# A change to a kernel

A Trainium2 kernel in raw Bass. Each change is traced through the code before it is run; then its result is given, and at the end why.

## The inputs

From the reference program:

~~~python
D_MODEL = 1024
BATCH = 1
SEQ = 512
DEPTH = 2
DEC_BATCH = 1
DEC_SEQ = 32
PAST_LEN = 1024
CHUNK = 64
KEY_BLOCK = 16
N_AB = (DEPTH + 1) // 2
N_C = DEPTH // 2
D_A = D_MODEL
P_A = 64
H_A = D_A // P_A
N_A = 128
G_A = 2
CONV_K = 4
CONV_DIM_A = D_A + 2 * G_A * N_A
H_B = 4
DK_B = D_MODEL // 2 // H_B
DV_B = D_MODEL // H_B
GLA_LOWRANK = 16
GLA_GATE_NORM = 16.0
HGRN_EXPAND = 128
H_C = D_MODEL // HGRN_EXPAND
DK_C = HGRN_EXPAND
DV_C = D_MODEL // H_C
D_C = H_C * DK_C
D_FF = 2816
EPS = 1e-6
TINY = 1e-30
IN_AB = D_A + CONV_DIM_A + H_A + 2 * H_B * DK_B + 2 * H_B * DV_B + GLA_LOWRANK
IN_C = 2 * D_C + 2 * H_C * DV_C
F32 = jnp.float32
kernel_name = 'hybrid_ssd_gla_hgrn2_macaron_stream'
~~~

The reference program's inputs, by name, type and shape:

~~~text
x_prompt: float32 [1, 512, 1024]
x_sample: float32 [1, 32, 1024]
state_ssm: float32 [1, 1, 16, 64, 128]
state_conv: float32 [1, 1, 3, 1536]
state_gla: float32 [1, 1, 4, 128, 256]
state_hgrn: float32 [1, 1, 8, 128, 128]
norm_ffn1: float32 [2, 1024]
ffn1_w_gu: float32 [2, 1024, 5632]
ffn1_w_down: float32 [2, 2816, 1024]
norm_mix: float32 [2, 1024]
ab_w_in: float32 [1, 1024, 5664]
ssm_conv_w: float32 [1, 4, 1536]
ssm_conv_b: float32 [1, 1536]
ssm_dt_bias: float32 [1, 16]
ssm_a_log: float32 [1, 16]
ssm_d: float32 [1, 16]
ssm_norm_w: float32 [1, 1024]
gla_w_gk: float32 [1, 16, 512]
gla_b_gk: float32 [1, 512]
gla_norm_w: float32 [1, 256]
ab_w_out: float32 [1, 2048, 1024]
c_w_in: float32 [1, 1024, 4096]
hgrn_lb_logits: float32 [1, 1024]
hgrn_norm_w: float32 [1, 128]
c_w_out: float32 [1, 1024, 1024]
norm_ffn2: float32 [2, 1024]
ffn2_w_gu: float32 [2, 1024, 5632]
ffn2_w_down: float32 [2, 2816, 1024]
norm_final: float32 [1024]
~~~

## The kernel

This version passes the check below. Parts that the changes do not touch are left out, as marked.

~~~python
from contextlib import ExitStack
import concourse.bass as bass
from concourse import mybir
F = mybir.dt.float32
FR = mybir.dt.float32r
I32 = mybir.dt.int32
ALU = mybir.AluOpType
ACT = mybir.ActivationFunctionType
ds = bass.ds
P = 128
D = 1024
KT = D // P
TP, TS = 512, 32
T = TP + TS
HT = T // 2
FRONT = 288
REST = T - FRONT
CH = 128
NC = TP // CH
TPAD = TP + CH
FF = 2816
FT = FF // P
GROUPS = [(0, 8), (8, 6), (14, 8)]
PLAIN = 4
PAIRS = FT - PLAIN
# ... lines 26 to 31 left out
CREDIT = 4
# ... lines 33 to 37 left out
NV = 143
# ... lines 39 to 45 left out
def dense_plan():
# ... lines 47 to 50 left out
    def ffn(tag):
        phase(f"{tag}_up", 2 * PLAIN, KT)
        for g, (_, nf) in enumerate(GROUPS):
            phase(f"{tag}_down{g}", KT, nf)
# ... lines 55 to 72 left out
def build(nc, a, o):
    phases, unit_rows = dense_plan()
    plan = {name: (u, n, k) for name, u, n, k in phases}
    with ExitStack() as ctx:
        def sem(name):
            return ctx.enter_context(nc.semaphore(name))
        def at(name, shape, offset, dt=F):
            return nc.alloc_sbuf_tensor_at(name, [P] + list(shape), dt, offset=offset)
# ... lines 81 to 91 left out
        V = at("V", [2, 4, 4 * P], w[0])
# ... lines 93 to 104 left out
        vec = place("vec", [NV], w)
        cst = place("cst", [36], w)
# ... lines 107 to 110 left out
        nvec = place("nvec", [48], w)
        free = w[0]
        w = [free]
# ... lines 114 to 120 left out
        w = [free]
        AB = place("AB", [2, 8, T], w, FR)
        AH, AL = AB[:, 0], AB[:, 1]
        late = w[0] + 2 * 7 * 4 * P * 4 - 9 * HT * 4
        WH, WL, WS = {}, {}, {}
        for b in (1, 0):
# ... lines 127 to 132 stand in the diff
        TG = place("TG", [2, T], w)
        AV = place("AV", [T], w)
        UR = place("UR", [HT], w)
        RT = place("RT", [T], w)
        US = place("US", [2, HT], w)
        YRS = place("YRS", [NC + 1], w)
        DH = at("DH", [HT], late)
        XN = at("XN", [HT], late + HT * 4)
        TF = at("TF", [3, HT], late + 2 * HT * 4)
        T3 = at("T3", [4, HT], late + 5 * HT * 4)
        YF = at("YF", [2, T], tg_at)
        yout = at("yout", [NC + 1, D], xt_at)
        assert (NC + 1) * D <= 2 * 4 * 3 * HT
        w = [free]
        DTG = place("DTG", [T], w)
        WGK = place("WGK", [512], w)
# ... lines 149 to 152 left out
        DTK = at("DTK", [7, NC + 1, HA], yh_at)
        ROWS = at("ROWS", [T], yh_at + T * 4)
        SQY = at("SQY", [2, T], yh_at + 4 * T * 4)
        yl_at = yh_at + KT * T * 4
        Y = at("Y", [KT, T], yl_at)
        BC = place("BC", [4, T], w)
        XX = place("XX", [2, T], w)
# ... lines 160 to 165 left out
        HIO = at("HIO", [KT, P], h0_at)
# ... lines 167 to 207 left out
        ON = place("ON", [KT, T], w)
        GG = place("GG", [2, T], w)
        GOB = at("GOB", [2, KT, T], GM["xl_at"], FR)
        GOH, GOL = GOB[:, 0], GOB[:, 1]
        assert GM["qw_at"] == GM["xl_at"] + KT * T * 4
        w = [free]
# ... lines 214 to 216 left out
        PD = ctx.enter_context(nc.psum_tensor("PD", [P, 4, 512], F))
        PM = ctx.enter_context(nc.psum_tensor("PM", [P, 4, 512], F))
        cum_rows = nc.dram_tensor("cum_rows", (HA, T), F, kind="Internal").ap()
# ... lines 220 to 225 left out
        def bank(s, which):
            if s % 2 == 0:
                return {"sum": PM[:, 0, 0:HT], "front": PM[:, 2, 0:HT], "rear": PM[:, 3, 0:HT]}[which]
            b = 2 * (1 - plan[FFNS[s // PAIRS][0] + "_down0"][0] % 2)
            return {"sum": PM[:, 1, 0:HT], "front": PD[:, b, 0:HT], "rear": PD[:, b + 1, 0:HT]}[which]
        def groups(f):
            out = []
            for g, (f0, nf) in enumerate(GROUPS):
                out.append((g, nf, [PAIRS * f + t - PLAIN for t in range(f0, f0 + nf) if t >= PLAIN]))
            return out
# ... lines 236 to 242 stand in the diff
        def part_at(s, part):
            order = ("plain", "diff", "sum") if first_two(s) else ("diff", "plain", "sum")
            return 3 * s + order.index(part) + 1
        def slot_of(s):
            t = PLAIN + s % PAIRS
            return t - max(f0 for f0, _ in GROUPS if f0 <= t)
        product_at = {}
        for f in range(len(FFNS)):
            for _, _, ss in groups(f):
                turns = [(ss[0], p) for p in (1, 5, 6, 2, 7)]
                for s in ss:
# ... lines 254 to 260 stand in the diff
            return s - 1 if s % PAIRS >= 2 else s - s % PAIRS
        def two(x):
            return x.rearrange("p (s t) -> p s t", s=2)
        def tile(x, m):
            return x[:, ds(m, 1), :].rearrange("p a t -> p (a t)")
        names = """hi_ready lo_ready unit_done pair_read consts_made early_psum early_vec x_psum h_ready
# ... lines 267 to 274 left out
            pair_high pair_low pair_sums product_done pair_copied c22_made parts_high parts_made""".split()
        S = {n: sem(n) for n in names}
        raw_landed = [sem(f"raw_landed{s}") for s in range(4)]
        x_landed = [sem(f"x_landed{s}") for s in range(5)]
        pair_landed = [sem(f"pair_landed{b}") for b in range(2)]
        y_stored = sem("y_stored")
        passed = {e: sem(f"waits_passed_{e}") for e in ("sp", "pe")}
        engines = {"sp": nc.sync, "act": nc.scalar, "dve": nc.vector, "pe": nc.tensor, "pool": nc.gpsimd}
# ... lines 283 to 297 left out
        def _(sp):
# ... lines 299 to 309 left out
            def first_loads():
                xp = a["x_prompt"].rearrange("b (c t) d -> t (b c) d", t=CH)
                gu = a["ffn1_w_gu"][0].rearrange("(k p) n -> p k n", p=P)
                def part(q):
                    sp.dma_start(xin[:, 0:NC, 2 * P * q:2 * P * q + 2 * P], xp[:, :, 2 * P * q:2 * P * q + 2 * P]).then_inc(x_landed[q], 16)
                def weight(b):
                    c = (b % 2) * FF + b // 2 * P
                    load(b, b, gu[:, :, c:c + P], KT).then_inc(raw_landed[b], 16)
# ... lines 318 to 334 left out
                weight(2)
                weight(3)
            def ffn(f, gu, down, start=0):
# ... lines 338 to 363 stand in the diff
            wy = a["ab_w_out"][0][0:D, :].rearrange("(k p) n -> p k n", p=P)
            wo = a["ab_w_out"][0][D:2 * D, :].rearrange("(k p) n -> p k n", p=P)
            cin = a["c_w_in"][0].rearrange("(k p) n -> p k n", p=P)
            cout = a["c_w_out"][0].rearrange("(k p) n -> p k n", p=P)
            first_loads()
            ffn(0, a["ffn1_w_gu"][0], a["ffn1_w_down"][0], 1)
# ... lines 370 to 415 left out
            for n, (dst, src) in enumerate(((o["ssm_p"], HIO), (o["ssm_s"], HSIO))):
                sp.wait_ge(S["hout_copied"], n + 1)
                for e in range(2):
                    sp.dma_start(dst.rearrange(ssm, e=2)[e * PA:(e + 1) * PA], src[e * PA:(e + 1) * PA, :, :]).then_inc(S["hout_stored"], 16)
# ... lines 420 to 439 left out
            for k, c in enumerate((0, 1, 2, NC)):
                sp.wait_ge(S["y_scaled"], k + 1)
                dst = o["y_p"][0, c * CH:(c + 1) * CH, :] if c < NC else o["y_s"][0]
                sp.dma_start(dst, yout[0:CH if c < NC else TS, c, :]).then_inc(y_stored, 16)
# ... lines 444 to 447 left out
        def _(pool):
            pool.sem_inc(S["lo_ready"], CREDIT)
# ... lines 450 to 488 left out
            pool.wait_ge(S["unit_done"], plan["ab_heads"][0] + CREDIT)
# ... lines 490 to 494 left out
        def _(act):
# ... lines 496 to 498 left out
            def hi(ps, i, k):
                hold("act", raw_landed[ps % 4], 16 * i + 16 * (ps // 4 + 1))
                if ps == plan["ab_small"][0]:
                    act.wait_ge(S["lowrank_landed"], 16)
                hold("act", S["unit_done"], 4 * i + (ps - 1 + CREDIT))
                A(whi[ps % 2][:, 0:k, :], raw[ps % 4][:, 0:k, :], ACT.Copy).then_inc(S["hi_ready"], 1)
            def run(name, evac, begun=False):
# ... lines 506 to 516 left out
                for b in range(min(4, n)):
                    ahead = u0 + 4 * i + b + 2
                    if ahead < len(unit_rows):
                        hi(ahead, 0, unit_rows[ahead])
                    evac(i, b)
            def x_high(e, m, turn, final=False):
                hold("act", S["h_ready"], turn + (e * KT + 1))
                if not final:
                    A(tile(XH, m), tile(H, m), ACT.Copy, scale=vec[:, ds(m + NORM_COL[e], 1)]).then_inc(S["xh_ready"], 1)
# ... lines 526 to 528 left out
            def x_out(e, m, turn, final=False):
                x_high(e, m, turn, final)
                x_square(e, m, turn)
            def rms(e, name=None):
# ... lines 533 to 536 left out
                if name:
                    hi(plan[name][0] + 2, 0, KT)
                act.wait_ge(S["ms_ready"], e)
                A(two(LR[:, :]), PM[:, 0:2, 0:HT], ACT.Ln, scale=1.0 / D, bias=eps[:, 0:1])
                act.drain()
                A(RS[:, :], LR[:, :], ACT.Exp, scale=-0.5).then_inc(S["rs_ready"], 1)
            def plain_hi(s):
                b = s % 2
# ... lines 545 to 551 stand in the diff
                A(WH[b][:, 3:5, :], WS[b][:, 0:2, :], ACT.Copy).then_inc(S["pair_high"], 1)
            def sum_hi(s):
                b = s % 2
                act.wait_ge(S["pair_sums"], 2 * s + 2)
                A(WH[b][:, 5:7, :], WS[b][:, 2:4, :], ACT.Copy).then_inc(S["pair_high"], 1)
            def p1_copy(s):
                act.wait_ge(S["product_done"], product_at[s, 1])
                if s >= 2:
                    act.wait_ge(S["act_made"], hidden_of(s - 2) + 1)
                A(bank(s, "sum"), bank(s, "front"), ACT.Copy).then_inc(S["pair_copied"], 1)
            def u2_copy(s):
                act.wait_ge(S["product_done"], product_at[s, 6])
                if s:
                    act.wait_ge(S["gate_scaled"], hidden_of(s - 1) + 1)
                A(US[:, 0, :], bank(s, "sum"), ACT.Copy).then_inc(S["pair_copied"], 1)
            def u3_copy(s):
                act.wait_ge(S["product_done"], product_at[s, 7])
                if s:
                    act.wait_ge(S["c22_made"], s)
                A(US[:, 1, :], bank(s, "sum"), ACT.Copy).then_inc(S["pair_copied"], 1)
# ... lines 572 to 577 left out
            def t_first(f, r):
                c = NORM_COL[FFNS[f][1]]
                act.wait_ge(S["parts_made"], 13 * f + 3 * r + 1)
                A(TF[:, 0, :], DH[:, :], ACT.Copy, scale=vec[:, c + r:c + r + 1])
                A(XN[:, :], H[:, r + 4, HT:T], ACT.Copy, scale=nvec[:, c + r + 4:c + r + 5])
                act.drain().then_inc(S["parts_high"], 1)
            def t_highs(f, r):
                act.wait_ge(S["parts_made"], 13 * f + 3 * r + 2)
                A(XT[:, 0, r, :, :], TF[:, :, :], ACT.Copy).then_inc(S["parts_high"], 1)
            def t3_highs(f):
                u0 = plan[FFNS[f][0] + "_up"][0]
                act.wait_ge(S["unit_done"], u0 + 2 * PLAIN + CREDIT)
# ... lines 590 to 596 stand in the diff
                silu_set()
                for b in range(n):
                    if 0 < b < n - 2:
# ... lines 600 to 623 stand in the diff
                        u3_copy(s)
                        if s > s0:
                            act_hi(hidden_of(s - 1), slot_of(s - 1))
                        if s < last:
                            p1_copy(s + 1)
# ... lines 629 to 639 stand in the diff
                    closing = g == len(GROUPS) - 1
                    if closing and final:
                        last_outs(f"{tag}_down{g}", e)
                        return
                    for j in range(KT):
# ... lines 645 to 655 stand in the diff
            def turned_out(m):
                act.wait_ge(S["yt_psum"], m + 1)
                A(yout[:, :, m * P:(m + 1) * P], PM[:, 2 * (m % 2):2 * (m % 2) + 2, :].rearrange("p s t -> p (s t)")[:, 0:5 * P]
                  .rearrange("p (c k) -> p c k", c=NC + 1), ACT.Copy).then_inc(S["yt_copied"], 1)
            def last_outs(name, e):
                u0, n, k = plan[name]
                logs_set()
                for m in range(n):
                    if u0 + m + 2 < len(unit_rows):
                        hi(u0 + m + 2, 0, k)
# ... lines 666 to 669 left out
                A(YRS[:, 0:NC], PD[:, 0, 0:NC], ACT.Ln, scale=1.0 / D, bias=eps[:, 0:1])
                A(YRS[0:TS, NC:NC + 1], PD[0:TS, 0, NC:NC + 1], ACT.Ln, scale=1.0 / D, bias=eps[0:TS, 0:1])
                turned_out(n - 1)
                act.drain()
                A(YRS[:, 0:NC], YRS[:, 0:NC], ACT.Exp, scale=-0.5)
                A(YRS[0:TS, NC:NC + 1], YRS[0:TS, NC:NC + 1], ACT.Exp, scale=-0.5)
                act.drain().then_inc(S["y_rs"], 1)
                act.wait_ge(S["y_rs"], 1)
                A(yout[:, 3, :], yout[:, 3, :], ACT.Copy, scale=YRS[:, 3:4]).then_inc(S["ya_scaled"], 1)
# ... lines 679 to 683 left out
            act.wait_ge(S["early_psum"], 1)
            A(vec[:, 0:16], PD[:, 2, 0:16], ACT.Copy)
            A(nvec[:, 0:16], PD[:, 2, 0:16], ACT.Copy, scale=-1.0)
            act.drain().then_inc(S["early_vec"], 1)
            def first_x(m):
                act.wait_ge(S["h_ready"], m + 1)
                A(XH[:, m, :], H[:, m, :], ACT.Copy, scale=vec[:, V_F1 + m:V_F1 + m + 1]).then_inc(S["xh_ready"], 1)
# ... lines 691 to 697 left out
            act.wait_ge(S["early_vec"], 1)
# ... lines 699 to 716 left out
            A(RCOL[:, :], SSQ[:, :], ACT.Ln, scale=1.0 / D, bias=eps[:, 0:1])
            act.drain()
            A(RCOL[:, :], RCOL[:, :], ACT.Exp, scale=-0.5).then_inc(S["early_vec"], 1)
# ... lines 720 to 731 stand in the diff
            ub, ux, uy = plan["ab_bc"][0], plan["ab_xz"][0], plan["ab_outy0"][0]
            X, E_, U, UM, EQ, LG, DTA = (DTK[:, n, :, :] for n in range(7))
            def dt_exps():
# ... lines 735 to 738 left out
                A(E_, E_, ACT.Exp, scale=-1.0)
# ... lines 740 to 744 left out
            def first_tap(k):
# ... lines 746 to 749 left out
                A(CV[k % 2][:, :], XE[k % 2][:, 0:T + 3], ACT.Identity, scale=vec[:, V_CW + CONV[k]:V_CW + CONV[k] + 1],
                  bias=vec[:, V_CB + CONV[k]:V_CB + CONV[k] + 1]).then_inc(S["first_tap"], 1)
            def conv_silu(k):
                dst = BC[:, k, :] if k < 4 else XX[:, k % 2, :]
                act.wait_ge(S["conv_ready"], k + 1)
                A(dst[:, 0:TP], CV[k % 2][:, 0:TP], ACT.Silu)
                A(dst[:, TP:T], CV[k % 2][:, TP + 3:T + 3], ACT.Silu).then_inc(S["xc_ready"], 1)
# ... lines 757 to 783 left out
            def decays(j):
                A(LM[:, :, :, :], LM[:, :, :, :], ACT.Exp, scale=-1.0).then_inc(S["lm_exp"], 1)
# ... lines 786 to 806 left out
            def y_rstd(g):
# ... lines 808 to 810 left out
                A(RY[:, :], RY[:, :], ACT.Exp, scale=-0.5).then_inc(S["y_rstd"], 1)
# ... lines 812 to 893 left out
            def heads(name, nh, m, g0, scale, t0):
# ... lines 895 to 905 left out
                def store_states(j):
                    dst = lambda which: o[state_name + which][0, 0][j:j + 1, :, :].rearrange("h k v -> k (h v)")
                    act.dma_start(dst("_p"), m["s"][:, NC - 1, :]).then_inc(S["sp_stored"], 16)
                    act.dma_start(dst("_s"), m["s"][:, NC, :]).then_inc(S["ss_stored"], 16)
# ... lines 910 to 941 left out
                def decay(j):
                    act.wait_ge(S["b_ready"], j + g0 + 1)
                    A(e1[:, :], bw[:, :], ACT.Exp, scale=scale).then_inc(S["e1_ready"], 1)
# ... lines 945 to 950 left out
                def exps(j, lo, up):
                    for n in range(lo, up):
                        act.wait_ge(S["tree_diff"], (LV - 2) * (j + g0) + (n + 1))
                        t = TP if n < 2 else T
                        A(m["xl"][:, n, 0:t], m["xl"][:, n, 0:t], ACT.Exp, scale=scale).then_inc(S["tree_exp"], 1)
# ... lines 956 to 960 left out
                def turned(j):
                    act.wait_ge(S["turned"], (nv + 1) * (j + 1) + t0)
                    for v in range(nv + 1):
                        if v < nv:
                            dst = m["vt"][:, :, v * P:(v + 1) * P]
# ... lines 966 to 997 left out
                def rstd(j):
# ... lines 999 to 1003 left out
                    A(m["rh"][:, :], m["rh"][:, :], ACT.Exp, scale=-0.5).then_inc(S["o_rstd"], 1)
# ... lines 1005 to 1167 left out
        def _(dve):
            TT, STT, TSC = dve.tensor_tensor, dve.scalar_tensor_tensor, dve.tensor_scalar
            def lo(u):
                k = unit_rows[u]
                dve.wait_ge(S["hi_ready"], u + 1)
                TT(wlo[u % 2][:, 0:k, :], raw[u % 4][:, 0:k, :],
                   whi[u % 2][:, 0:k, :].bitcast(F), ALU.subtract).then_inc(S["lo_ready"], 1)
            def lo_ahead(u0, b, i, k, last):
# ... lines 1176 to 1182 left out
                TT(wlo[u % 2][:, 0:k, :], raw[u % 4][:, 0:k, :],
                   whi[u % 2][:, 0:k, :].bitcast(F), ALU.subtract).then_inc(S["lo_ready"], 1)
# ... lines 1185 to 1193 left out
            def run_low(name, evac, count):
                u0, n, _ = plan[name]
                for m in range(n):
                    dve.wait_ge(S["unit_done"], u0 + m + 1 + CREDIT)
# ... lines 1198 to 1200 left out
            def x_low(e, m, turn):
                hold("dve", S["xh_ready"], turn + (e * KT + 1))
                STT(tile(XL, m), tile(H, m), vec[:, ds(m + NORM_COL[e], 1)], tile(XH, m).bitcast(F),
                    ALU.mult, ALU.subtract).then_inc(S["xl_ready"], 1)
# ... lines 1205 to 1208 left out
            def x_out(e, m, turn, final=False):
                if not final:
# ... lines 1211 to 1215 left out
            def with_x(e, m, turn, final=False):
                dve.sem_inc(S["h_ready"], 1)
                if final:
                    if m >= 2:
                        dve.wait_ge(S["yt_psum"], m - 1)
                    TSC(YF[:, m % 2, :], H[:, m, :], vec[:, V_FIN + m:V_FIN + m + 1], None, ALU.mult).then_inc(S["yf_ready"], 1)
                x_out(e, m, turn, final)
            def residual(scale, m, ps):
                STT(two(H[:, m, :]), pair(ps), scale, two(H[:, m, :]), ALU.mult, ALU.add)
                dve.drain().then_inc(S["pair_read"], 1)
            def scaled_residual(m, ps):
                TT(RT[:, :], line(ps), RS[:, :], ALU.mult)
                dve.drain().then_inc(S["pair_read"], 1)
                STT(H[:, m, :], RT[:, :], 0.5, H[:, m, :], ALU.mult, ALU.add)
                dve.drain()
            def diffs(s):
                b = s % 2
# ... lines 1233 to 1248 stand in the diff
                dve.drain()
                dve.wait_ge(S["pair_high"], part_at(s, "diff"))
                TT(WL[b][:, 3:5, :], WS[b][:, 0:2, :], WH[b][:, 3:5, :].bitcast(F), ALU.subtract).then_inc(S["pair_low"], 1)
# ... lines 1252 to 1258 stand in the diff
                TT(WL[b][:, 5:7, :], WS[b][:, 2:4, :], WH[b][:, 5:7, :].bitcast(F), ALU.subtract).then_inc(S["pair_low"], 1)
            def gate_front(s):
                dve.wait_ge(S["product_done"], product_at[s, 2])
                TT(TG[:, s % 2, 0:HT], bank(s, "front"), RS[:, 0:HT], ALU.mult)
            def up_rear(s):
                dve.wait_ge(S["pair_copied"], 3 * s + 3)
                TT(UR[:, :], bank(s, "rear"), US[:, 1, :], ALU.add).then_inc(S["c22_made"], 1)
            def gate_rear(s):
                dst = TG[:, s % 2, HT:T]
                dve.wait_ge(S["product_done"], product_at[s, 3])
                TT(dst, bank(s, "rear"), US[:, 0, :], ALU.add)
                dve.drain()
                TT(dst, dst, RS[:, HT:T], ALU.mult)
                dve.drain().then_inc(S["gate_scaled"], 1)
            def activation(s):
                k = hidden_of(s)
                dve.wait_ge(S["silu_done"], k + 1)
                dve.wait_ge(S["product_done"], product_at[s, 4])
                dve.wait_ge(S["ah_ready"], k)
                TT(AV[:, 0:HT], bank(s, "sum"), TG[:, s % 2, 0:HT], ALU.mult)
                TT(AV[:, HT:T], UR[:, :], TG[:, s % 2, HT:T], ALU.mult)
                dve.drain().then_inc(S["act_made"], 1)
            def act_lo(k, slot):
                dve.wait_ge(S["ah_ready"], k + 1)
                TT(AL[:, slot, :], AV[:, :], AH[:, slot, :].bitcast(F), ALU.subtract).then_inc(S["al_ready"], 1)
            def t_diff(r):
                TT(DH[:, :], H[:, r, 0:HT], H[:, r, HT:T], ALU.subtract)
                dve.drain().then_inc(S["parts_made"], 1)
            def t_rest(f, r):
                c = NORM_COL[FFNS[f][1]]
                dve.wait_ge(S["parts_high"], 9 * f + 2 * r + 1)
                STT(TF[:, 1, :], XN[:, :], -1.0, TF[:, 0, :], ALU.mult, ALU.subtract)
                STT(T3[:, r, :], H[:, r, HT:T], nvec[:, c + r:c + r + 1], XN[:, :], ALU.mult, ALU.add)
                dve.drain()
                STT(TF[:, 2, :], H[:, r + 4, 0:HT], vec[:, c + r + 4:c + r + 5], TF[:, 1, :], ALU.mult, ALU.subtract)
                dve.drain().then_inc(S["parts_made"], 1)
            def t_lows(f, r):
                dve.wait_ge(S["parts_high"], 9 * f + 2 * r + 2)
                TT(XT[:, 1, r, :, :], TF[:, :, :], XT[:, 0, r, :, :].bitcast(F), ALU.subtract)
                dve.drain().then_inc(S["parts_made"], 1)
            def t3_lows(f):
                dve.wait_ge(S["parts_high"], 9 * f + 9)
                TT(XL[:, 0:4, HT:T], T3[:, :, :], XH[:, 0:4, HT:T].bitcast(F), ALU.subtract)
                dve.drain().then_inc(S["parts_made"], 1)
            def ffn(f, e, begun=False, final=False):
                tag = FFNS[f][0]
                up0, n, _ = plan[f"{tag}_up"]
# ... lines 1306 to 1316 stand in the diff
                    if b % 2 == 0:
                        TT(TG[:, t % 2, :], line(up0 + b), RS[:, :], ALU.mult)
                        dve.drain().then_inc(S["pair_read"], 1)
# ... lines 1320 to 1323 left out
                        TT(AV[:, :], line(up0 + b), TG[:, t % 2, :], ALU.mult)
                        dve.drain().then_inc(S["pair_read"], 1)
                        dve.sem_inc(S["act_made"], 1)
# ... lines 1327 to 1343 stand in the diff
                    s0, last = ss[0], ss[-1]
# ... lines 1345 to 1352 stand in the diff
                    last_sums(s0 + 1)
                    sum_lo(s0 + 1)
                    for s in ss:
                        if s > s0:
                            activation(s - 1)
                        if s + 2 <= last:
                            diffs(s + 2)
                            sums(s + 2)
# ... lines 1361 to 1373 stand in the diff
                            sum_lo(s + 2)
                    activation(last)
                    act_lo(hidden_of(last), slot_of(last))
                    closing = g == len(GROUPS) - 1
                    if closing:
                        clear_acc()
                    for j in range(KT):
                        dve.wait_ge(S["unit_done"], u0 + j + 1 + CREDIT)
                        scaled_residual(j, u0 + j)
                        if closing:
# ... lines 1384 to 1397 stand in the diff
                dve.tensor_copy(H[:, m, :], PM[:, 2 * (m % 2):2 * (m % 2) + 2, :].rearrange("p s t -> p (s t)")[:, 0:T])
                dve.drain().then_inc(S["h_ready"], 1)
            dve.memset(xin[32:64, NC, :], 0.0)
# ... lines 1401 to 1403 left out
            dve.wait_ge(S["early_vec"], 1)
            for m in range(KT):
# ... lines 1406 to 1408 left out
                STT(XL[:, m, :], H[:, m, :], vec[:, V_F1 + m:V_F1 + m + 1], XH[:, m, :].bitcast(F),
                    ALU.mult, ALU.subtract).then_inc(S["xl_ready"], 1)
                if m == 5:
                    lo(0)
            dve.wait_ge(S["early_vec"], 2)
# ... lines 1414 to 1416 left out
            lo(1)
            lo(2)
            dve.wait_ge(S["masks_made"], 1)
            ffn(0, 1, begun=True)
            dve.wait_ge(S["early_vec"], 3)
            TT(LB[:, 0, :], vec[:, V_LB:V_LB + KT], vec[:, V_LB:V_LB + KT], ALU.subtract).then_inc(S["late_rows"], 1)
# ... lines 1423 to 1441 left out
            def row(k, ps):
                e, out = XE[k % 2], line(ps)
                dve.wait_ge(S["unit_done"], ps + 1 + CREDIT)
# ... lines 1445 to 1459 left out
            def gate_row(m):
                ps = ux + 2 * m + 1
                dve.wait_ge(S["unit_done"], ps + 1 + CREDIT)
# ... lines 1463 to 1472 left out
            def dt_plus():
                dve.wait_ge(S["dt_exp"], 1)
                TSC(U, E_, 1.0, None, ALU.add).then_inc(S["dt_plus"], 1)
# ... lines 1476 to 1581 left out
            def y_low(m):
                dve.wait_ge(S["yh_ready"], m + 1)
                TT(YL[:, m, :], Y[:, m, :], YH[:, m, :].bitcast(F), ALU.subtract).then_inc(S["yl_ready"], 1)
            def part(b):
                dve.wait_ge(S["unit_done"], uy + b + 1 + CREDIT)
# ... lines 1587 to 1665 left out
            def heads(name, nh, m, g0, weights, first, t0):
# ... lines 1667 to 1670 left out
                scale = 1.0 / 16.0
# ... lines 1672 to 1677 left out
                def units(h, b):
                    dve.wait_ge(S["unit_done"], 4 * h + (u0 + b + 1 + CREDIT))
                    if gla:
                        dst = (q_of(h), k_of(h), m["vw"][:, 0, 0:T], m["vw"][:, 1, 0:T])[b]
                        v = b - 2
                    else:
                        dst = (m["qr"][:, :], m["fr"][:, 0, :], m["vw"][:, 0, 0:T], m["gr"][:, :])[b]
# ... lines 1685 to 1691 left out
                    if gla and b == 0:
                        STT(two(dst), pair(u0 + b), float(P) ** -0.5, two(RS[:, :]), ALU.mult, ALU.mult).then_inc(S["st_ready"], 1)
                    else:
                        TT(two(dst), pair(u0 + b), two(RS[:, :]), ALU.mult).then_inc(S["st_ready"], 1)
# ... lines 1696 to 1718 left out
                def diffs(j, lo, up):
                    for n in range(lo, up):
                        hf = TREE[n]
                        t = TP if n < 2 else T
                        bn = b_[:, 0:t].rearrange("p (n s r) -> p n s r", s=2, r=hf)
                        xn = m["xl"][:, n, 0:t].rearrange("p (n s r) -> p n s r", s=2, r=hf)
                        mid = bn[:, :, 0, hf - 1:hf].broadcast_to([P, t // (2 * hf), hf])
                        TT(xn[:, :, 0, :], mid, bn[:, :, 0, :], ALU.subtract)
                        TT(xn[:, :, 1, :], bn[:, :, 1, :], mid, ALU.subtract)
                        dve.drain().then_inc(S["tree_diff"], 1)
# ... lines 1729 to 1754 left out
                def add_squares(j):
                    if gla:
                        dve.wait_ge(S["o_copied"], j + 1)
                        TT(m["sq"][:, 0, :], m["sq"][:, 0, :], m["sq"][:, 1, :], ALU.add).then_inc(S["squares_added"], 1)
# ... lines 1759 to 1782 left out
                def out(j):
                    dve.wait_ge(S["o_rstd"], j + g0 + 1)
                    for v in range(nv):
                        dst = ON[:, 2 * j + v, :] if gla else m["o"][:, v, :]
# ... lines 1787 to 1863 left out
            def gate(m):
                dve.wait_ge(S["unit_done"], plan["ab_g"][0] + m + 1 + CREDIT)
# ... lines 1866 to 1871 left out
            def gated_lo(m):
                dve.wait_ge(S["goh_ready"], m + 1)
                TT(GOL[:, m, :], ON[:, m, :], GOH[:, m, :].bitcast(F), ALU.subtract).then_inc(S["gol_ready"], 1)
# ... lines 1875 to 1918 left out
            def last_hgrn():
                u0 = plan["c_open"][0]
                def part(m):
                    dve.wait_ge(S["unit_done"], u0 + m + 1 + CREDIT)
# ... lines 1923 to 1944 left out
                def whole(m, ps):
                    dve.wait_ge(S["unit_done"], ps + 1 + CREDIT)
                    residual(1.0, m, ps)
                    dve.sem_inc(S["h_ready"], 1)
                def last_row(m):
                    if m < OPEN - 1:
                        dve.wait_ge(S["last_done"], m + 1)
                    else:
                        dve.wait_ge(S["unit_done"], plan["c_last"][0] + 1 + CREDIT)
# ... lines 1954 to 1994 left out
            for j in range(KT):
                dve.wait_ge(S["unit_done"], u0 + j + 1 + CREDIT)
# ... lines 1997 to 2016 left out
        def _(pe):
            mm = pe.matmul
            def row_products(ps, r, x, first, final, before=None):
                out = line(ps)
                front, rest = out[:, 0:FRONT], out[:, FRONT:T]
                hi, lo = whi[ps % 2][:, r, :], wlo[ps % 2][:, r, :]
# ... lines 2023 to 2052 left out
            def unit_rows(ps, r0, r1, k, x, before=None):
                if r0 == 0:
                    pe.wait_ge(S["lo_ready"], ps + 1 + CREDIT)
                    pe.wait_ge(S["pair_read"], ps - 1 + CREDIT)
# ... lines 2057 to 2080 left out
            def product(s, p):
                b, w, out = s % 2, W_OF[p], bank(s, BANK_OF[p])
                if p <= 3:
                    k0, t0 = ((0, 0), (4, 0), (4, HT))[p - 1]
                    moving = XB[:, :, k0:k0 + 4, t0:t0 + HT]
                elif p == 7:
                    moving = XB[:, :, 0:4, HT:T]
# ... lines 2088 to 2090 left out
                for q in range(4):
                    hi, lo = WH[b][:, w, q * P:(q + 1) * P], WL[b][:, w, q * P:(q + 1) * P]
                    mm(out, hi, moving[:, 0, q, :], start=q == 0 and opens, stop=False, skip_group_check=not opens)
                    mm(out, hi, moving[:, 1, q, :], start=False, stop=False, skip_group_check=not opens)
                    last = mm(out, lo, moving[:, 0, q, :], start=False, stop=q == 3, skip_group_check=not opens)
                last.then_inc(S["product_done"], 1)
            def p1(s, lines_free=0):
                if lines_free:
                    pe.wait_ge(S["pair_read"], lines_free + CREDIT)
# ... lines 2100 to 2105 stand in the diff
                product(s, 2)
            def p3(s):
                pe.wait_ge(S["pair_low"], part_at(s, "sum"))
                pe.wait_ge(S["c22_made"], s + 1)
                product(s, 3)
# ... lines 2111 to 2113 left out
            def p5(s):
                pe.wait_ge(S["pair_low"], part_at(s, "diff"))
                if s >= 2:
                    pe.wait_ge(S["gate_scaled"], hidden_of(s - 2) + 1)
                if s % PAIRS == 0:
                    pe.wait_ge(S["parts_made"], 13 * (s // PAIRS) + 12)
                product(s, 5)
            def p6(s):
                pe.wait_ge(S["pair_low"], part_at(s, "sum"))
                pe.wait_ge(S["pair_copied"], 3 * s + 1)
                product(s, 6)
            def p7(s):
                if s % PAIRS == 0:
                    pe.wait_ge(S["parts_made"], 13 * (s // PAIRS) + 13)
                pe.wait_ge(S["pair_copied"], 3 * s + 2)
                product(s, 7)
            def ffn(f, e, final=False):
                tag = FFNS[f][0]
                if f:
                    run(f"{tag}_up", XB, x_parts(e), lambda: mean_square(e), ORDER if f == 3 else None)
                else:
                    run_rest(f"{tag}_up", XB)
                    pe.wait_ge(S["rs_ready"], 1)
                    for n in range(2):
                        mm(PM[:, n, 0:HT], whi[0][:, 0, :], XH[:, 0, 0:HT], start=True, stop=True)
                for g, nf, ss in groups(f):
                    u0 = plan[f"{tag}_down{g}"][0]
                    units_before = plan[f"{tag}_up"][0] + 2 * PLAIN if g == 0 else u0
                    base = FT * f + GROUPS[g][0]
                    before = parts_of(S["ah_ready"], S["al_ready"], base, base)
                    s0, last = ss[0], ss[-1]
                    p1(s0)
                    p5(s0)
                    p6(s0)
                    p2(s0)
                    p7(s0)
                    for s in ss:
                        if s < last:
                            p1(s + 1, units_before if s == s0 else 0)
                            p4(s)
                            p2(s + 1)
                            p3(s)
                            p6(s + 1)
                            p5(s + 1)
# ... lines 2158 to 2165 stand in the diff
                        if final and g == len(GROUPS) - 1:
                            turn_out(j - 1)
            pe.sem_inc(S["unit_done"], CREDIT)
# ... lines 2169 to 2172 left out
            mm(PD[:, 2, 0:16], rows[0:16, 0, :], ident[0:16, 0:16], start=True, stop=True).then_inc(S["early_psum"], 1)
# ... lines 2174 to 2193 left out
            def low_rows(u, r0, r1):
                if r0 == 0:
                    pe.wait_ge(S["lo_ready"], u + 1 + CREDIT)
# ... lines 2197 to 2201 left out
            def rms_columns():
# ... lines 2203 to 2206 left out
                mm(PM[:, 1, 0:TS], ones[0:TS, :], DG[0:TS, NC, 0:TS], start=True, stop=True).then_inc(S["early_psum"], 1)
            def late_rows():
# ... lines 2209 to 2211 left out
                last.then_inc(S["early_psum"], 1)
# ... lines 2213 to 2385 left out
            def heads(name, nh, m, g0, t0, rows, before=None, after_first=None):
# ... lines 2387 to 2397 left out
                def turns(j):
# ... lines 2399 to 2410 left out
                    for c in range(3, NC + 1):
                        dst = PM[:, 3, (c - 2) * P:(c - 1) * P] if gla else PM[:, c - 1, HT:HT + P]
# ... lines 2413 to 2538 left out
            def last_row(q):
                ps = plan["c_last"][0]
                if q == 0:
                    pe.wait_ge(S["lo_ready"], ps + 1 + CREDIT)
# ... lines 2543 to 2585 left out
~~~

## The check

Each version is built for the chip and then run in the instruction-level simulator with its race detector on. The run must end, and the outputs must be finite and agree with the reference within bounds. A version can fail by a data race, a semaphore race, a deadlock, NaN or inf, wrong values, a read of memory that it has not written, or a refusal by the build. The simulator fills memory that was never written with NaN and refuses most reads of bytes that still belong to an earlier tile.

## Change 1, to the kernel above

~~~diff
--- before.py
+++ after.py
@@ -127,6 +127,7 @@
             WH[b] = place(f"WH{b}", [7, 4 * P], w, FR)
             WL[b] = place(f"WL{b}", [7, 4 * P], w, FR)
             WS[b] = at(f"WS{b}", [4, 4 * P], w[0] - 4 * 4 * P * 4)
+        VF = at("VF", [4, 4 * P], late + 9 * HT * 4 - 2 * 7 * 4 * P * 4)
         xt_at = w[0]
         XT = place("XT", [2, 4, 3, HT], w, FR)
         tg_at = w[0]
@@ -236,7 +237,9 @@
         def hidden_of(s):
             return FT * (s // PAIRS) + PLAIN + s % PAIRS
         def landing(s):
-            return s % 2 if s < PAIRS else 1 - s % 2
+            return 1 - s % 2 if s < PAIRS else s % 2
+        def blocks_of(s):
+            return VF if first_two(s) and s % 2 == 0 else V[:, landing(s)]
         def first_two(s):
             t = PLAIN + s % PAIRS
             return any(f0 <= t < f0 + 2 or (f0 == 0 and t < PLAIN + 2) for f0, _ in GROUPS)
@@ -254,7 +257,7 @@
                     if s < ss[-1]:
                         turns += [(s + 1, 1), (s, 4), (s + 1, 2), (s, 3), (s + 1, 6), (s + 1, 5), (s + 1, 7)]
                     else:
-                        turns += [(s, 4), (s, 3)]
+                        turns += [(s, 3), (s, 4)]
                 for turn in turns:
                     product_at[turn] = len(product_at) + 1
         def users(s):
@@ -338,26 +341,34 @@
                 tag = FFNS[f][0]
                 gu = gu.rearrange("(k p) n -> p k n", p=P)
                 columns(f"{tag}_up", start=start, view=lambda b, i: gu[:, :, ds(i * (2 * P) + ((b % 2) * FF + b // 2 * P), P)])
+                def pair_load(s):
+                    dst, b, t = blocks_of(s), landing(s), PLAIN + s % PAIRS
+                    dst = dst.rearrange("p a (k n) -> p (a k) n", n=P)
+                    up = gu[:, :, FF + t * P:FF + (t + 1) * P]
+                    sp.dma_start(dst[:, 0:8, :], gu[:, :, t * P:(t + 1) * P]).then_inc(pair_landed[b], 16)
+                    sp.dma_start(dst[:, 8:12, :], up[:, 4:8, :]).then_inc(pair_landed[b], 16)
+                    sp.dma_start(dst[:, 12:16, :], up[:, 0:4, :]).then_inc(pair_landed[b], 16)
+                if f:
+                    sp.wait_ge(S["parts_made"], 13 * f + 1)
+                pair_load(PAIRS * f)
                 for g, nf, ss in groups(f):
                     f0 = GROUPS[g][0]
                     u0 = plan[f"{tag}_down{g}"][0]
-                    for s in ss:
-                        b, t = landing(s), PLAIN + s % PAIRS
-                        if s in ss[:2]:
-                            sp.wait_ge(S["lo_ready"], max(u for u in range(u0) if u % 4 // 2 == b) + 1 + CREDIT)
-                        if s >= 2:
+                    for s in ss[1:]:
+                        if s in ss[1:3]:
+                            sp.wait_ge(S["lo_ready"], max(u for u in range(u0) if u % 4 // 2 == landing(s)) + 1 + CREDIT)
+                        else:
                             sp.wait_ge(S["pair_low"], 3 * (s - 1))
-                        blocks = V[:, b, :, :].rearrange("p a (k n) -> p (a k) n", n=P)
-                        sp.dma_start(blocks[:, 0:8, :], gu[:, :, t * P:(t + 1) * P]).then_inc(pair_landed[b], 16)
-                        up = gu[:, :, FF + t * P:FF + (t + 1) * P]
-                        sp.dma_start(blocks[:, 8:12, :], up[:, 4:8, :]).then_inc(pair_landed[b], 16)
-                        sp.dma_start(blocks[:, 12:16, :], up[:, 0:4, :]).then_inc(pair_landed[b], 16)
+                        pair_load(s)
                     dn = down[f0 * P:(f0 + nf) * P, :].rearrange("(k p) n -> p k n", p=P)
                     for j in range(KT):
                         u = u0 + j
                         if j < 4:
                             sp.wait_ge(S["pair_low"], 3 * (max(s for s in ss if landing(s) == u % 4 // 2) + 1))
                         load(u, u % 4, dn[:, :, j * P:(j + 1) * P], nf).then_inc(raw_landed[u % 4], 16)
+                        if j == 5 and g < len(GROUPS) - 1:
+                            sp.wait_ge(S["product_done"], product_at[ss[-1], 3])
+                            pair_load(ss[-1] + 1)
             def plain(w, col):
                 return lambda b, i: w[:, :, ds(i * (4 * P) + (col + b * P), P)]
             win = a["ab_w_in"][0].rearrange("(k p) n -> p k n", p=P)
@@ -545,7 +556,9 @@
                 act.wait_ge(pair_landed[landing(s)], 48 * (s // 2 + 1))
                 if users(s):
                     act.wait_ge(S["product_done"], product_at[users(s) - 1, 4])
-                A(WH[b][:, 0:3, :], V[:, landing(s), 0:3, :], ACT.Copy).then_inc(S["pair_high"], 1)
+                if first_two(s) and s % 2:
+                    act.wait_ge(S["pair_low"], part_at(s - 1, "sum"))
+                A(WH[b][:, 0:3, :], blocks_of(s)[:, 0:3, :], ACT.Copy).then_inc(S["pair_high"], 1)
             def diff_hi(s):
                 b = s % 2
                 act.wait_ge(S["pair_sums"], 2 * s + 1)
@@ -590,7 +603,7 @@
                 A(XH[:, 0:4, HT:T], T3[:, :, :], ACT.Copy).then_inc(S["parts_high"], 1)
             def silu_set():
                 act.preload_act_table_set("silu_and_others")
-            def ffn(f, e, name=None, final=False):
+            def ffn(f, e, name=None, final=False, after_first=None):
                 tag = FFNS[f][0]
                 up0, n, _ = plan[f"{tag}_up"]
                 s0 = PAIRS * f
@@ -600,24 +613,28 @@
                         hi(up0 + b + 2, 0, KT)
                     if b < 4:
                         t_first(f, b)
-                        t_highs(f, b)
                     if b % 2 == 0:
                         silu(FT * f + b // 2, b // 2 % 2)
                     else:
                         act_hi(FT * f + b // 2, b // 2)
-                    if b == n - 3:
+                    if b < 4:
+                        t_highs(f, b)
+                    if b == 1 and after_first:
+                        after_first()
+                    if b == 4:
                         plain_hi(s0)
                         diff_hi(s0)
-                    if b == n - 2:
+                    if b == 5:
                         sum_hi(s0)
+                    if b == 6:
+                        plain_hi(s0 + 1)
+                        diff_hi(s0 + 1)
                 for g, nf, ss in groups(f):
                     s0, last = ss[0], ss[-1]
                     u0 = plan[f"{tag}_down{g}"][0]
                     if g == 0:
                         t3_highs(f)
                     p1_copy(s0)
-                    plain_hi(s0 + 1)
-                    diff_hi(s0 + 1)
                     u2_copy(s0)
                     sum_hi(s0 + 1)
                     for s in ss:
@@ -629,11 +646,11 @@
                         if s + 2 <= last:
                             diff_hi(s + 2)
                             plain_hi(s + 2)
-                        else:
-                            hi(u0 + s + 1 - last, 0, nf)
                         silu(hidden_of(s), s % 2)
                         if s < last:
                             u2_copy(s + 1)
+                        if s + 2 > last:
+                            hi(u0 + s + 1 - last, 0, nf)
                         if s + 2 <= last:
                             sum_hi(s + 2)
                     act_hi(hidden_of(last), slot_of(last))
@@ -645,11 +662,16 @@
                         ahead = u0 + j + 2
                         if j < KT - 2 or closing:
                             hi(ahead, 0, unit_rows[ahead])
-                        if j == KT - 3 and not closing:
-                            plain_hi(last + 1)
-                            diff_hi(last + 1)
-                        if j == KT - 2 and not closing:
-                            sum_hi(last + 1)
+                        if not closing:
+                            if j == 2:
+                                plain_hi(last + 1)
+                            if j == 3:
+                                diff_hi(last + 1)
+                            if j == 4:
+                                sum_hi(last + 1)
+                            if j == 6:
+                                plain_hi(last + 2)
+                                diff_hi(last + 2)
                         if closing:
                             x_out(e, j, j)
                 rms(e, name)
@@ -720,12 +742,13 @@
             hi(2, 0, KT)
             act.wait_ge(S["early_psum"], 2)
             A(RS[:, :], PM[:, 0:2, :].rearrange("p s t -> p (s t)")[:, 0:T], ACT.Copy).then_inc(S["rs_ready"], 1)
-            act.wait_ge(S["early_psum"], 3)
-            A(vec[:, 16:NV], PM[:, 2, 16:NV], ACT.Copy)
-            A(nvec[:, 16:48], PM[:, 2, 16:48], ACT.Copy, scale=-1.0)
-            A(cst[:, :], PM[:, 2, 2 * P:2 * P + 36], ACT.Copy)
-            act.drain().then_inc(S["early_vec"], 1)
-            ffn(0, 1)
+            def late_vec():
+                act.wait_ge(S["early_psum"], 3)
+                A(vec[:, 16:NV], PM[:, 2, 16:NV], ACT.Copy)
+                A(nvec[:, 16:48], PM[:, 2, 16:48], ACT.Copy, scale=-1.0)
+                A(cst[:, :], PM[:, 2, 2 * P:2 * P + 36], ACT.Copy)
+                act.drain().then_inc(S["early_vec"], 1)
+            ffn(0, 1, after_first=late_vec)
             run("ab_small", lambda i, b: None)
             def weights(u):
                 hi(u, 0, unit_rows[u])
@@ -1233,16 +1256,16 @@
                 dve.wait_ge(pair_landed[landing(s)], 48 * (s // 2 + 1))
                 if users(s):
                     dve.wait_ge(S["product_done"], product_at[users(s) - 1, 7])
-                TT(WS[b][:, 0:2, :], V[:, landing(s), 0:3:2, :], V[:, landing(s), 3:4, :].to_broadcast([P, 2, 4 * P]), ALU.subtract)
+                TT(WS[b][:, 0:2, :], blocks_of(s)[:, 0:3:2, :], blocks_of(s)[:, 3:4, :].to_broadcast([P, 2, 4 * P]), ALU.subtract)
                 dve.drain().then_inc(S["pair_sums"], 1)
             def sums(s):
                 b = s % 2
-                TT(WS[b][:, 2, :], WS[b][:, 1, :], V[:, landing(s), 0, :], ALU.add)
+                TT(WS[b][:, 2, :], WS[b][:, 1, :], blocks_of(s)[:, 0, :], ALU.add)
             def last_sums(s):
                 b = s % 2
                 if users(s):
                     dve.wait_ge(S["product_done"], product_at[users(s) - 1, 3])
-                TT(WS[b][:, 3, :], V[:, landing(s), 1, :], WS[b][:, 2, :], ALU.subtract)
+                TT(WS[b][:, 3, :], blocks_of(s)[:, 1, :], WS[b][:, 2, :], ALU.subtract)
                 dve.drain().then_inc(S["pair_sums"], 1)
             def diff_lo(s):
                 b = s % 2
@@ -1252,7 +1275,7 @@
             def plain_lo(s):
                 b = s % 2
                 dve.wait_ge(S["pair_high"], part_at(s, "plain"))
-                TT(WL[b][:, 0:3, :], V[:, landing(s), 0:3, :], WH[b][:, 0:3, :].bitcast(F), ALU.subtract).then_inc(S["pair_low"], 1)
+                TT(WL[b][:, 0:3, :], blocks_of(s)[:, 0:3, :], WH[b][:, 0:3, :].bitcast(F), ALU.subtract).then_inc(S["pair_low"], 1)
             def sum_lo(s):
                 b = s % 2
                 dve.wait_ge(S["pair_high"], part_at(s, "sum"))
@@ -1306,11 +1329,12 @@
                 s0 = PAIRS * f
                 if not begun:
                     lo(up0 + 2)
-                t_diff(0)
                 for b in range(n):
                     k, t = FT * f + b // 2, b // 2
+                    if 0 < b < 5:
+                        t_lows(f, b - 1)
                     if b < 4:
-                        t_rest(f, b)
+                        t_diff(b)
                     if b == 0:
                         dve.wait_ge(S["rs_ready"], e)
                     dve.wait_ge(S["unit_done"], up0 + b + 1 + CREDIT)
@@ -1327,17 +1351,18 @@
                     if 0 < b < n - 2:
                         lo(up0 + b + 2)
                     if b < 4:
-                        t_lows(f, b)
-                    if b < 3:
-                        t_diff(b + 1)
-                    if b == n - 3:
+                        t_rest(f, b)
+                    if b == 4:
                         diffs(s0)
                         sums(s0)
+                    if b == 5:
                         plain_lo(s0)
-                    if b == n - 2:
                         diff_lo(s0)
+                    if b == 6:
                         last_sums(s0)
                         sum_lo(s0)
+                        diffs(s0 + 1)
+                        sums(s0 + 1)
                     if b % 2:
                         act_lo(k, t)
                 for g, nf, ss in groups(f):
@@ -1345,8 +1370,6 @@
                     u0 = plan[f"{tag}_down{g}"][0]
                     if g == 0:
                         t3_lows(f)
-                    diffs(s0 + 1)
-                    sums(s0 + 1)
                     plain_lo(s0 + 1)
                     diff_lo(s0 + 1)
                     gate_front(s0)
@@ -1361,13 +1384,13 @@
                         up_rear(s)
                         if s + 2 <= last:
                             diff_lo(s + 2)
-                        else:
-                            lo(u0 + s + 1 - last)
                         if s > s0:
                             act_lo(hidden_of(s - 1), slot_of(s - 1))
                         if s < last:
                             gate_front(s + 1)
                         gate_rear(s)
+                        if s + 2 > last:
+                            lo(u0 + s + 1 - last)
                         if s + 2 <= last:
                             last_sums(s + 2)
                             plain_lo(s + 2)
@@ -1384,14 +1407,20 @@
                             with_x(e, j, j, final)
                         if j < KT - 2 or closing and u0 + j + 2 < len(unit_rows):
                             lo(u0 + j + 2)
-                        if j == KT - 3 and not closing:
-                            diffs(last + 1)
-                            sums(last + 1)
-                            plain_lo(last + 1)
-                        if j == KT - 2 and not closing:
-                            diff_lo(last + 1)
-                            last_sums(last + 1)
-                            sum_lo(last + 1)
+                        if not closing:
+                            if j == 2:
+                                diffs(last + 1)
+                                sums(last + 1)
+                            if j == 3:
+                                plain_lo(last + 1)
+                            if j == 4:
+                                diff_lo(last + 1)
+                                last_sums(last + 1)
+                            if j == 5:
+                                sum_lo(last + 1)
+                            if j == 6:
+                                diffs(last + 2)
+                                sums(last + 2)
             dve.sem_inc(S["pair_read"], CREDIT)
             def take_x(m):
                 dve.wait_ge(S["x_psum"], m + 1)
@@ -2100,6 +2129,8 @@
                 pe.wait_ge(S["pair_low"], part_at(s, "plain"))
                 if s >= 2:
                     pe.wait_ge(S["gate_scaled"], hidden_of(s - 2) + 1)
+                else:
+                    pe.wait_ge(S["early_vec"], 3)
                 product(s, 1)
             def p2(s):
                 pe.wait_ge(S["pair_copied"], 3 * s + 1)
@@ -2158,8 +2189,8 @@
                             p7(s + 1)
                         else:
                             unit_rows(u0, 0, 2, nf, AB, before)
+                            p3(s)
                             p4(s)
-                            p3(s)
                             unit_rows(u0, 2, nf, nf, AB, before)
                     for j in range(1, KT):
                         unit(u0 + j, 0, nf, AB)
~~~

### Trace

1. Hunks in order.
 - `VF` is a new SBUF alias.
 - `landing` flips parity, and `blocks_of` sends some steps to `VF`.
 - The last step's turns become p3, p4.
 - SP gets `pair_load`, an early load of each group's first pair, and a new wait on `product_done`.
 - `plain_hi` gains a wait on `pair_low`.
 - ACT moves the `t_highs`, `plain_hi`, `diff_hi`, `sum_hi` and `hi` calls.
 - `late_vec` moves inside the first ffn.
 - DVE reads `blocks_of`, and its `t_*`, `diffs`, `sums` and `lo` calls move. `diffs(s0 + 1)` now runs at b == 6, before `t3_lows`.
 - PE p1 waits for `early_vec` 3, and p3 precedes p4 at the last step.

2. Layout. Let A be the offset after AB. The loop places b = 1 first, and 7*512*4 = 14336 bytes. So WH1 is [A, A+14336) and WL1 is [A+14336, A+28672). WS1 is the last 8192 bytes, [A+20480, A+28672). `late` = A + 28672 - 9792 = A+18880. `VF` = late + 9792 - 28672 = A, 8192 bytes long, which is WH1 rows 0 to 3. T3 = late + 5*1088 = A+24320, up to A+28672.

3. Which steps use VF? The groups hold s = 0..3, 4..9 and 10..17. `first_two` and even gives s = 0, 4, 10 (plus 18 per ffn). These steps compute in WH0, so VF in WH1 does not meet their own high parts. Does `plain_hi(1)` overwrite VF while DVE still reads it for s = 0? It waits `part_at(s - 1, "sum")` = 3. `sum_lo(0)` makes that count, after `diffs(0)`, `sums(0)`, `plain_lo(0)` and `last_sums(0)` in the DVE queue. The added wait orders those reads.

4. Landing counts. For f = 0, even s counts on `pair_landed[1]`: s = 0 needs 48, s = 2 needs 96, s = 4 needs 144. Can the loads of s = 0 and s = 2 mix on one semaphore? SP waits for lo of unit 7 before s = 2. DVE does `lo(7)` at b = 5, after `diffs(0)` at b = 4 has waited for 48. For s = 6 the required lo comes at j >= 3, after `diffs(4)` at j = 2. For f = 1 the even steps move to semaphore 0, where nine odd steps have been counted; s = 18 needs 480, the tenth. The counts agree.

5. V reuse. s = 3 lands where s = 1 was and waits `pair_low` 6, which covers s = 0 and 1. s = 7 waits 18, which covers s = 5. These loads are ordered after the readers.

6. Early VF load of s = 4. The bytes are WH1 rows 0 to 3, last used by s = 3. SP says `sp.wait_ge(S["product_done"], product_at[ss[-1], 3])` and then `pair_load(ss[-1] + 1)`. The last step's turns are now `[(s, 3), (s, 4)]`, and PE issues `p3(s)` and then `p4(s)`. With s = 0..3 there are 5 + 3*7 + 2 = 28 products: p3(3) is number 27 and p4(3) number 28. The wait passes at 27.

7. Does p4 read WH1 rows 0 to 3? `W_OF` is left out. `plain_hi` guards rows 0:3 by product 4 of the previous user, `diffs` guards rows 3:5 by product 7, and `last_sums` guards the sum rows by product 3. The algebra agrees. The rows hold gate low-k, gate high-k and up high-k, and p1 and p2 take the gate pieces. `activation` takes p4's bank as the up front half, which needs the plain up block, row 2. That row is A+4096..A+6144, inside VF. The DMA writes it through `dst[:, 8:12, :]`.

8. Could another chain order the load after p4(3)? SP first issues loads j = 0..5. The printed waits for j < 4 are on `pair_low`. The body of `load` is left out; raw slot reuse needs the reads by hi and lo of the earlier unit, hence `lo(u0 + 1)` for j = 5. DVE issues that lo after `gate_rear(last)`, which waits for product 3, and before `activation(last)`, which waits for product 4. On ACT, `hi(u0 + 1)` follows `silu(last)` and waits for no product 4. Its `hold` on unit_done asks only for units before u0. No printed line orders the DMA write after p4's read. Nothing but time separates them, so this is an unordered read and write. Group 1 repeats it with s = 9 and s = 10.

9. Moved `diffs(s0 + 1)` and `sums(s0 + 1)`. For s = 1 they write WS1 rows 0:2, [A+20480, A+24576), and row 2, [A+24576, A+26624). T3 starts at A+24320. `t_rest(f, r)` wrote T3 rows at b = 0..3, and `t3_highs` and `t3_lows` read them only at the start of group 0. The diffs at b = 6 come before both. Is ACT's read ordered? ACT's `diff_hi(1)` waits for `pair_sums`, and at b = 7 `act_hi` waits for `act_made`, which DVE raises after the sums. So `t3_highs` always reads T3 with its first rows overwritten by weight differences. p7's moving operand is then wrong and finite: wrong values on every schedule.

10. Remaining places. The `parts_made` order is still diff, rest, lows for each r (1, 2, 3, then 4), matching `3 * r + 1` and `3 * r + 2`. `t_first(1)` waits for 4, after `t_lows(0)`, so TF is safe. ACT's `act_hi` at b = 1 needs `act_made`, which DVE gives before `t_rest(1)`, so no cycle appears. `late_vec` reads PM bank 2 later than before, and p1's wait for `early_vec` 3 keeps `bank(0, "front")` clear of it. Operands stay fp32 in SBUF, and the stepped view `0:3:2` has the shape it had.

11. Deadlock through the early load: DVE at j = 2 waits for s = 4's data. SP needs `lo(u0 + 1)` and product 27, both available before j = 0 ends. It is reachable.

12. Weighing. Two faults stand. The T3 overwrite is certain, but it shows only when outputs are compared. The VF load against p4(3)'s weight read is unordered and would be reported during the run by the race detector, in the first ffn. It rests on the unseen `W_OF` entry, which the printed waits support. The forecast is a data race first, with wrong values behind it.

Verdict before the run: it fails with a data race (chance of passing: 4 in 100).

### Result

The version read memory that it had not written, or went out of bounds.

~~~text
RuntimeError: Attempt to read data for sbuf tensor T3_99 (id: 56) accessed memory that's potentially conflicting with
  - WS1_84 (line 80, 
~~~

## Trying a fix

Step 9 found it: T3_99 is `T3`, WS1_84 is `WS1`; the cut message's line 80 is `at`. Because `t3_highs` needs every plain unit, the early `diffs`, `sums` and `diff_hi` must follow the T3 conversions. Steps 6 to 8 require waiting for product 4.

~~~diff
--- before.py
+++ after.py
@@ -368,5 +368,5 @@
                         load(u, u % 4, dn[:, :, j * P:(j + 1) * P], nf).then_inc(raw_landed[u % 4], 16)
                         if j == 5 and g < len(GROUPS) - 1:
-                            sp.wait_ge(S["product_done"], product_at[ss[-1], 3])
+                            sp.wait_ge(S["product_done"], product_at[ss[-1], 4])
                             pair_load(ss[-1] + 1)
             def plain(w, col):
@@ -629,5 +629,4 @@
                     if b == 6:
                         plain_hi(s0 + 1)
-                        diff_hi(s0 + 1)
                 for g, nf, ss in groups(f):
                     s0, last = ss[0], ss[-1]
@@ -636,4 +635,6 @@
                         t3_highs(f)
                     p1_copy(s0)
+                    if g == 0:
+                        diff_hi(s0 + 1)
                     u2_copy(s0)
                     sum_hi(s0 + 1)
@@ -1362,6 +1363,4 @@
                         last_sums(s0)
                         sum_lo(s0)
-                        diffs(s0 + 1)
-                        sums(s0 + 1)
                     if b % 2:
                         act_lo(k, t)
@@ -1371,4 +1370,6 @@
                     if g == 0:
                         t3_lows(f)
+                        diffs(s0 + 1)
+                        sums(s0 + 1)
                     plain_lo(s0 + 1)
                     diff_lo(s0 + 1)
~~~

`t3_lows` waits for ACT's read and reads T3 itself before `diffs` writes WS1. `diff_hi` follows `t3_highs`, so no cycle forms, and `plain_hi` still counts before it. The VF load now waits for count 28 instead of 27 in group 0, which PE reaches without that load. The remaining risk is a hidden fault in VF's early tenants or left-out waits. A pass is more likely than not. Chance of passing: 77 in 100.

The patched version passed the check.

The run confirms that `T3` is converted before `WS1` is written over it; it was not made on a chip. The patch cures that, giving up the b == 6 start of `diffs(s0 + 1)`, `sums(s0 + 1)` and `diff_hi(s0 + 1)` in group 0. "Must follow the T3 conversions" holds only at `T3`'s present offset; free bytes elsewhere would do. The `VF` load now waits for product 4. That this is needed rests on `p4` reading those rows, which the left-out `W_OF` decides, and no run tested that wait alone.

## Why change 1 failed

The deciding rule is in the check: the simulator refuses most reads of bytes held under another tile. Before change 1, DVE's queue placed `t3_lows(f)`, which waits for ACT's read of `T3`, ahead of the writes to `WS1`. A chip would be harmed: by the code, `t3_highs` would copy weight differences into `XH`.

The trace in hindsight. Step 9 found the exact overlap and order, but closed on "wrong and finite: wrong values on every schedule". Step 12 repeated that it "shows only when outputs are compared". Both assumed that the simulator lets an aliased read through. The check says it refuses "most reads of bytes that still belong to an earlier tile", and `T3` and `WS1` are separate names from `at(...)`. That makes the overwrite an error at the first read.

Step 12's ranking, a data race first, was wrong too. `t3_highs(f)` opens group 0 on ACT, ahead of `p1_copy(s0)`, which p6 and hence every later product needs. The suspected DMA waits for product 27. So the certain fault also comes first.

The suspicion in steps 6 to 8, a load of `VF` with only `product_at[ss[-1], 3]` awaited, is not shown by any run. The failing version stopped before that load, and the patched version waits for product 4, so its pass does not test it.

To carry over. When a change moves a write earlier, or a read later, in a kernel that aliases SBUF by offset, compute the byte ranges and look for a tile on the same bytes that is written before that write and read after it, with no fresh write of its own between. Under this checker most such reads between two names are refused at once, before any value is compared.
